# A change to a kernel

A Trainium2 kernel in raw Bass for eight cores. Each change is traced through the code before it is run; then its result is given, and at the end why.

## The inputs

From the reference program:

~~~python
D_MODEL = 2048
BATCH = 2
SEQ = 4096
DEPTH = 1
N_MEM = 256
ATT_HEAD_DIM = 128
ATT_WIDTH = D_MODEL // 2
ATT_HEADS = ATT_WIDTH // ATT_HEAD_DIM
MOBA_BLOCK = 256
MOBA_TOPK = 3
Q_CHUNK = 64
SGU_WIDTH = D_MODEL // 2
SGU_CHUNK = 128
SGU_GROUP_DIM = 128
SGU_GROUPS = SGU_WIDTH // SGU_GROUP_DIM
MEM_HEADS = 4
MEM_WIDTH = D_MODEL // 2
MEM_HEAD_DIM = MEM_WIDTH // MEM_HEADS
N_BRANCH = 3
DN_ALPHA = (2 * DEPTH) ** 0.25
DN_BETA = (8 * DEPTH) ** -0.25
LN_EPS = 1e-5
IN_WIDTHS = (ATT_WIDTH, ATT_WIDTH, ATT_WIDTH, ATT_WIDTH,
             SGU_WIDTH, SGU_WIDTH, SGU_WIDTH,
             MEM_WIDTH, MEM_WIDTH,
             N_BRANCH * D_MODEL)
def setup_inputs(seed: int = 0) -> dict:
    key = jax.random.key(seed)
    ks = jax.random.split(key, 32)
    def nrm(k, shape, fan_in, scale=1.0):
        return jax.random.normal(k, shape, jnp.float32) * (scale * fan_in ** -0.5)
    in_scales = (1.0, 1.0, DN_BETA, 1.0, DN_BETA, DN_BETA, 1.0, 1.0, 1.0, 1.0)
    w_in = jnp.concatenate([nrm(ks[10 + i], (D_MODEL, w), D_MODEL, sc)
                            for i, (w, sc) in enumerate(zip(IN_WIDTHS, in_scales))], axis=1)
    return {
        'x': jax.random.normal(ks[0], (BATCH, SEQ, D_MODEL), jnp.float32),
        'mem': jax.random.normal(ks[1], (BATCH, N_MEM, D_MODEL), jnp.float32),
        'w_in': w_in,
        'w_mem_k': nrm(ks[2], (D_MODEL, MEM_WIDTH), D_MODEL),
        'w_mem_v': nrm(ks[3], (D_MODEL, MEM_WIDTH), D_MODEL, DN_BETA),
        'w_s': nrm(ks[4], (SGU_GROUPS, SGU_CHUNK, SGU_CHUNK), SGU_CHUNK),
        'b_s': 1.0 + 0.1 * jax.random.normal(ks[5], (SGU_GROUPS, SGU_CHUNK), jnp.float32),
        'ln_v_g': 1.0 + 0.02 * jax.random.normal(ks[6], (SGU_WIDTH,), jnp.float32),
        'ln_v_b': 0.02 * jax.random.normal(ks[7], (SGU_WIDTH,), jnp.float32),
        'w_branch_attn': nrm(ks[8], (ATT_WIDTH, D_MODEL), ATT_WIDTH, DN_BETA),
        'w_branch_sgu': nrm(ks[9], (SGU_WIDTH, D_MODEL), SGU_WIDTH, DN_BETA),
        'w_branch_mem': nrm(ks[20], (MEM_WIDTH, D_MODEL), MEM_WIDTH, DN_BETA),
        'w_out': nrm(ks[21], (D_MODEL, D_MODEL), D_MODEL, DN_BETA),
        'ln_g': 1.0 + 0.02 * jax.random.normal(ks[22], (D_MODEL,), jnp.float32),
        'ln_b': 0.02 * jax.random.normal(ks[23], (D_MODEL,), jnp.float32),
    }
~~~

## The kernel

This version passes the check below. Parts that the changes do not touch are left out, as marked.

~~~python
import concourse.bass as bass
import concourse.mybir as mybir
import numpy as np
from contextlib import ExitStack
from concourse.bass_utils import run_bass_kernel_spmd
F32 = mybir.dt.float32
BF16 = mybir.dt.bfloat16
AF = mybir.ActivationFunctionType
ALU = mybir.AluOpType
AX = mybir.AxisListType
BIGM = 1.0e4
SCALE_A = 128.0 ** -0.5
# ... lines 13 to 15 left out
KB = 1024
class Sem:
    def __init__(self, handle, name, counts):
        self.handle, self.name, self.n = handle, name, 0
        self.known = counts.get(name)
        self.now = {}
    def up(self, *event, by=1):
        self.n += by
        self.now[event] = self.n
        return by
# ... lines 26 to 30 left out
    def wait_ge(self, sem, *event):
        v = sem.value(event)
        if v > self.past.get(sem.name, 0):
            self.h.wait_ge(sem.handle, v)
            self.past[sem.name] = v
class Banks:
    def __init__(self, known):
        self.known, self.now, self.emptied, self.turn = known, {}, {}, {}
    def take(self, pe, ring, tile, *emptied_by):
        i = self.turn.get(ring, 0)
        self.turn[ring] = i + 1
        bank = ring[i % len(ring)]
        for sem, *event in self.emptied.get(bank, ()):
            pe.wait_ge(sem, *event)
        self.emptied[bank] = emptied_by
        self.now[tile] = bank
        return bank
    def of(self, *tile):
        return self.known[tile] if self.known else 0
def attention_units():
    units = []
    for half in range(2):
# ... lines 53 to 65 left out
UNITS = attention_units()
NU = len(UNITS)
# ... lines 68 to 76 stand in the diff
def build(counts, places):
    nc = bass.Bass("TRN2", target_bir_lowering=False)
    di = lambda name, shape: nc.dram_tensor(name, shape, F32, kind="ExternalInput").ap()
# ... lines 80 to 97 left out
    lng_d = di("lng", [1, 2048])
    lnb_d = di("lnb", [1, 2048])
# ... lines 100 to 109 stand in the diff
        def sem(name):
            s = Sem(st.enter_context(nc.semaphore(name)), name, counts)
            sems.append(s)
            return s
# ... lines 114 to 120 stand in the diff
        trib = sbt("trib", [128, 128], BF16)
        past_s = sbt("past_s", [128, 8, 16], F32)
        pm1 = sbt("pm1", [128, 8, 16], F32)
# ... lines 124 to 131 stand in the diff
        otmp = sbt("otmp", [128, 512], F32)
        bst = sbt("bst", [128, 8, 4, 6], F32)
        mvs = sbt("mvs", [128, 8, 2], F32)
        rstd = sbt("rstd", [128, 8], F32)
        nmr = sbt("nmr", [128, 8], F32)
        PS = [st.enter_context(nc.psum_tensor("ps%d" % i, [128, 512], F32)) for i in range(8)]
        def P(kb, n, dt=BF16):
            o = int(kb * 512)
            return R_P[:, o:o + n] if dt == BF16 else R_P[:, o:o + 2 * n].bitcast(F32)
        xT = R_XT[:, :].rearrange("p (k t) -> p k t", k=16)
# ... lines 142 to 166 stand in the diff
        sm = P(48, 128, F32).rearrange("p (t n) -> p t n", t=8)
        sel = P(48.5, 128, F32).rearrange("p (t n) -> p t n", t=8)
# ... lines 169 to 178 stand in the diff
        szc = [P(8 + 4 * i, 2048).rearrange("p (c t) -> p c t", c=2) for i in range(2)]
        gate = [P(16 + 4 * i, 1024, F32) for i in range(3)]
        wbr_sb = [[P(44 + 6 * p + 2 * br, 1024).rearrange("p (k n) -> p k n", k=8) for br in range(3)] for p in range(2)]
        m0, m1 = rden[:], otmp[:]
        wo_at = [[P(0, 8192), P(28, 8192), P(72, 6144), R_XT[:, 0:8192]][q].rearrange("p (k n) -> p k n", n=512) for q in range(4)]
# ... lines 184 to 188 left out
        l_ident, l_tri, l_trilf, l_wst, l_bs, l_memT = [sem("l_" + n) for n in "ident tri trilf wst bs memT".split()]
        l_past, l_addc, l_lnvg, l_lnvb, l_lng, l_lnb = [sem("l_" + n) for n in "past addc lnvg lnvb lng lnb".split()]
        l_xo = [sem("l_xo%d" % i) for i in range(9)]
        l_vg = [[sem("l_vg%d%d" % (half, i)) for i in range(9 - half)] for half in range(2)]
        l_wk = [sem("l_wk%d" % i) for i in range(8)]
        l_va = [[sem("l_va%d%d" % (i, j)) for j in range(2)] for i in range(2)]
        l_xc = [sem("l_xc%d" % i) for i in range(2)]
        l_ws = [sem("l_ws%d" % i) for i in range(4)]
        l_kt = [sem("l_kt%d" % i) for i in range(2)]
        l_vh = [sem("l_vh%d" % i) for i in range(2)]
# ... lines 199 to 214 stand in the diff
        dve_c, dve_kv, dve_sel, dve_msk, dve_fin, dve_ln, dve_mix, dve_mem, dve_mrg, dve_o, dve_vg = [
            sem("dve_" + n) for n in "c kv sel msk fin ln mix mem mrg o vg".split()]
# ... lines 217 to 227 left out
        for i, (n, c, _) in enumerate(W):
# ... lines 229 to 234 left out
        ALL8, SCORES, SIDE, PAIR = tuple(range(8)), (4, 5, 6, 7), (4, 5, 6, 7, 3), (6, 7)
        def pool_program(h):
# ... lines 237 to 288 left out
            def load_wo(q):
                for j in range(2):
# ... lines 291 to 294 left out
                    elif q == 2:
# ... lines 296 to 298 left out
            for c in range(4):
# ... lines 300 to 306 stand in the diff
            for fc in range(1, 16):
# ... lines 308 to 310 left out
                if fc in (3, 6, 9):
                    e.wait_ge(pe_mem, "pv", 3, 1, 1)
# ... lines 313 to 316 left out
        def sp_program(h):
            e = Engine(h)
            def load_kt(hd):
                h.dma_start(out=kt_sb[hd % 2], in_=kT_d[hd]).then_inc(l_kt[hd % 2].handle, l_kt[hd % 2].up(hd, by=16))
            def load_vh(hd):
                h.dma_start(out=vh_sb[hd % 2], in_=v_d[hd]).then_inc(l_vh[hd % 2].handle, l_vh[hd % 2].up(hd, by=16))
            def load_mask(hd, g):
                if hd >= 1:
                    e.wait_ge(dve_msk, hd - 1, max(i for i, u in enumerate(UNITS) if any(k[0] == g for k, _, _ in u[2])))
                e.wait_ge(st_sel, hd)
                src = sel_d[hd].rearrange("(n t) q -> n (t q)", t=8)[2 * g:2 * g + 2, 128 * g:1024].partition_broadcast(128)
                dst = mask[:, m_off[g]:m_off[g] + 2 * m_w[g]].rearrange("p (a w) -> p a w", a=2)
                h.dma_start(out=dst, in_=src).then_inc(l_mask[g].handle, l_mask[g].up(hd, by=16))
# ... lines 330 to 332 left out
            h.dma_start(out=lnvg_b, in_=lnvg_d.partition_broadcast(128)).then_inc(l_lnvg.handle, l_lnvg.up(by=16))
            h.dma_start(out=lnvb_b, in_=lnvb_d.partition_broadcast(128)).then_inc(l_lnvb.handle, l_lnvb.up(by=16))
# ... lines 335 to 339 left out
                h.dma_start(out=kT_d[hd][:, 0:1024], in_=kso[hd % 4]).then_inc(st_ko[hd % 4].handle, st_ko[hd % 4].up(hd, by=16))
# ... lines 341 to 346 stand in the diff
                e.wait_ge(act_kv, "k", g, 6)
                e.wait_ge(dve_kv, "k", g, 7)
                p0 = 1024 + 384 * g
                h.dma_start(out=kT_d[:, :, p0:p0 + 384].rearrange("h d t -> d h t"), in_=kst[g % 2]).then_inc(st_k[g % 2].handle, st_k[g % 2].up(g, by=16))
# ... lines 351 to 356 stand in the diff
                        s.handle, s.up(g, by=16))
                    if g == 7 and half == 0:
# ... lines 359 to 365 left out
                        h.dma_start(out=bsb, in_=bs_d.partition_broadcast(128)).then_inc(l_bs.handle, l_bs.up(by=16))
                        store_sel(h, e, 0)
                        for m in range(3):
                            load_mask(0, m)
            for half in range(2):
                e.wait_ge(st_vo[half])
# ... lines 372 to 411 stand in the diff
                    for br in range(3):
                        e.wait_ge(pe_br, 15, 1, br)
                h.dma_start(out=rr[tt], in_=xown[tt]).then_inc(l_rr[tt].handle, l_rr[tt].up(tt, by=16))
                if tt == 2:
                    h.dma_start(out=lng_b, in_=lng_d.partition_broadcast(128)).then_inc(l_lng.handle, l_lng.up(by=16))
                    h.dma_start(out=lnb_b, in_=lnb_d.partition_broadcast(128)).then_inc(l_lnb.handle, l_lnb.up(by=16))
            for tt in range(8):
                sl = tt % 6
                for j, cs in enumerate(PIECES[tt]):
                    e.wait_ge(dve_o, "y", tt, j)
                    s = st_out[sl][j]
                    h.dma_start(out=out_d[tt][:, cs], in_=rr[sl][:, cs]).then_inc(s.handle, s.up(tt, by=16))
# ... lines 424 to 430 left out
        def store_sel(h, e, hd):
            e.wait_ge(dve_sel, hd, "selT")
            h.dma_start(out=sel_d[hd], in_=selT).then_inc(st_sel.handle, st_sel.up(hd, by=16))
        def pe_program(h):
# ... lines 435 to 441 left out
            for part, pairs in enumerate(VG_PARTS):
                k0, k1 = 2 * pairs[0], 2 * pairs[-1] + 1
# ... lines 444 to 479 left out
            def proj(ring, name, c, half, ks=range(16)):
                sl = slot_of[name, c]
                if ks[0] == 0:
                    e.wait_ge(l_ws[sl], name, c)
                    if name in ("q", "qc"):
                        who = (act_kv if half == 0 else dve_kv, name, c, half)
                    else:
                        who = (act_proj, name, c, half)
                    bank_of[name] = banks.take(e, ring, (name, c, half), who)
                for kc in ks:
                    i = h.matmul(PS[bank_of[name]][:, :], lhsT=ws[sl][:, kc, :], rhs=xT[:, kc, half * 512:(half + 1) * 512], start=kc == 0, stop=kc == 15)
                if ks[-1] == 15:
                    i.then_inc(pe_proj.handle, pe_proj.up(name, c, half))
# ... lines 493 to 553 left out
            def score(hd, ui):
# ... lines 555 to 557 left out
                for (g, r), x0, x1 in UNITS[ui][2]:
                    k = k_pos(g, r) * 128
                    i = h.matmul(PS[b][:, c:c + x1 - x0], lhsT=kt_sb[hd % 2][:, k:k + 128], rhs=qT[hd % 2][:, x0:x1], start=True, stop=True)
                    c += x1 - x0
                i.then_inc(pe_att.handle, pe_att.up("s", hd, ui))
            def pv(hd, ui):
                half, g, parts = UNITS[ui]
# ... lines 565 to 621 stand in the diff
                    proj(SCORES, "z", nxt, 1)
# ... lines 623 to 631 left out
            def pv_c(hc, half, mt):
# ... lines 633 to 641 left out
                i = h.matmul(PS[2][:, :], lhsT=onesb[:], rhs=p, start=mt == 0, stop=mt == 1)
                i.then_inc(pe_mem.handle, pe_mem.up("pv", hc, half, mt))
# ... lines 644 to 649 stand in the diff
                for half in range(2):
                    for mt in range(2):
                        score_c(hc, half, mt)
                        proj(SIDE, *side[half], mt)
# ... lines 654 to 687 left out
        def act_program(h):
# ... lines 689 to 700 left out
            for hd in range(8):
# ... lines 702 to 704 left out
                h.copy(out=kso[hd % 4][:, 0:512], in_=PS[banks.of("ko", hd, 0)][:, :]).then_inc(act_kv.handle, act_kv.up("ko", hd))
# ... lines 706 to 708 left out
            for half in range(2):
# ... lines 710 to 716 stand in the diff
                    e.wait_ge(pe_att, "s", hd - 2, NU - 1)
                e.wait_ge(pe_proj, "q", hd, 0)
                h.copy(out=qT[hd % 2][:, 0:512], in_=PS[banks.of("q", hd, 0)][:, :]).then_inc(act_kv.handle, act_kv.up("q", hd, 0))
            def gated(name, c, dst, func):
                for half in range(2):
                    e.wait_ge(pe_proj, name, c, half)
                    h.activation(out=dst[:, half * 512:(half + 1) * 512], in_=PS[banks.of(name, c, half)][:, :], func=func).then_inc(
                        act_proj.handle, act_proj.up(name, c, half))
            for g in range(8):
# ... lines 726 to 732 left out
                for hd in range(0, 8, 2):
# ... lines 734 to 736 left out
                    h.copy(out=kst[g % 2][:, hd, :], in_=PS[banks.of("k", g, hd)][:, 0:384]).then_inc(act_kv.handle, act_kv.up("k", g, hd))
                e.wait_ge(dve_c, "wcb")
                e.wait_ge(pe_proj, "mk", g, 1)
                h.copy(out=mkT[:, g, :], in_=PS[banks.of("mk", g)][:, 0:256]).then_inc(act_mem.handle, act_mem.up("mk", g))
# ... lines 741 to 743 left out
                h.copy(out=mvt[g % 2], in_=PS[banks.of("mv", g)][:, 0:256]).then_inc(act_mem.handle, act_mem.up("mv", g))
                for half in range(2):
                    for t in range(3):
                        if KV_ON_ACT(t, half):
# ... lines 748 to 754 stand in the diff
            gated("zg", 0, szg, AF.Silu)
            gated("u", 0, gu, AF.Gelu_apprx_tanh)
            for half in range(2):
                e.wait_ge(st_v[0][half], 6)
            gated("z", 0, sz[0], AF.Silu)
            def qc_in(c):
                hc = c // 2
                if hc >= 2:
                    e.wait_ge(pe_mem, "s", hc - 2, 1, 1)
                elif hc == 0:
                    e.wait_ge(dve_mix, 7, 1, "y")
                e.wait_ge(pe_proj, "qc", c, 0)
                h.copy(out=qc[hc % 2][:, c % 2, 0:512], in_=PS[banks.of("qc", c, 0)][:, :]).then_inc(act_kv.handle, act_kv.up("qc", c, 0))
            for hd in range(8):
                nxt = hd + 1
                for ui, (half, g, parts) in enumerate(UNITS):
# ... lines 771 to 783 stand in the diff
                e.wait_ge(dve_mix, hd, 1, "y")
                gated("zg", nxt, szg, AF.Silu)
                gated("u", nxt, gu, AF.Gelu_apprx_tanh)
                if hd >= 1:
                    e.wait_ge(dve_fin, hd - 1, 1, "y")
# ... lines 789 to 794 left out
            def exp_c(hc, half, mt):
                k = hc * 4 + half * 2 + mt
# ... lines 797 to 803 stand in the diff
            def gate_in(br, fc, half):
                if fc >= 1:
                    e.wait_ge(dve_mrg, fc - 1, half, "m%d" % br)
                e.wait_ge(pe_proj, "g%d" % br, fc, half)
# ... lines 808 to 814 stand in the diff
                c = 2 * hc + 2
# ... lines 816 to 842 left out
                h.activation(out=rstd[:, tt:tt + 1], in_=mvs[:, tt, 1:2], func=AF.Sqrt, bias=LN_EPS, scale=1.0).then_inc(act_ln.handle, act_ln.up("o", tt))
# ... lines 844 to 849 stand in the diff
                        v = gv[:, tt, half * 512:(half + 1) * 512]
# ... lines 851 to 855 left out
                        h.tensor_tensor(out=v, in0=PS[banks.of("vg", part, tt, half)][:, :], in1=v, op=ALU.add).then_inc(dve_vg.handle, dve_vg.up(part, tt, half))
# ... lines 857 to 885 left out
            for hd in range(8):
                for half in range(2):
# ... lines 888 to 895 left out
                    h.reduce_sum(out=kms[:, hd, 16 * half:16 * half + 16:4], in_=ps[:, :].rearrange("p (a b) -> p a b", a=4), axis=AX.X).then_inc(
                        dve_kv.handle, dve_kv.up("kor", hd, half))
                norm_v(hd)
            for half in range(2):
# ... lines 900 to 906 stand in the diff
                    e.wait_ge(pe_att, "s", hd - 2, NU - 1)
                e.wait_ge(pe_proj, "q", hd, 1)
                h.tensor_copy(out=qT[hd % 2][:, 512:1024], in_=PS[banks.of("q", hd, 1)][:, :]).then_inc(dve_kv.handle, dve_kv.up("q", hd, 1))
# ... lines 910 to 913 left out
            def past_scores(hd):
                up = lambda what: dve_sel.up(hd, what)
                e.wait_ge(pe_att, "sb", hd)
# ... lines 917 to 941 left out
            def turned_sel(hd):
                if hd >= 1:
                    e.wait_ge(st_sel, hd - 1)
                e.wait_ge(pe_att, "selT", hd)
                h.tensor_copy(out=selT, in_=PS[banks.of("selT", hd)][:, 0:64].bitcast(BF16)).then_inc(dve_sel.handle, dve_sel.up(hd, "selT"))
            def memory_v(c):
                e.wait_ge(pe_mem, "mvT", c)
                h.tensor_copy(out=mvv[:, :, c * 128:(c + 1) * 128], in_=PS[banks.of("mvT", c)][:, 0:128].bitcast(BF16).rearrange("p (a b) -> p a b", a=2)).then_inc(
                    dve_mem.handle, dve_mem.up("mv", c))
            for g in range(8):
                if g == 7:
                    q_in(0)
                if g < 2:
                    for i in range(4):
# ... lines 956 to 961 stand in the diff
                    if hd % 2 == 1:
# ... lines 963 to 967 left out
                    h.reduce_sum(out=kms[:, hd, 4 * g + 1:4 * g + 4], in_=ps[:, 0:384].rearrange("p (a b) -> p a b", a=3), axis=AX.X).then_inc(
                        dve_kv.handle, dve_kv.up("kr", g, hd))
                if g == 7:
# ... lines 971 to 973 left out
                    h.tensor_scalar(out=kmb[:], in0=kmt[:], scalar1=1.0 / 256.0, scalar2=None, op0=ALU.mult).then_inc(dve_kv.handle, dve_kv.up("kmb"))
                for half in range(2):
                    for t in range(3):
# ... lines 977 to 980 left out
                        if not KV_ON_ACT(t, half):
# ... lines 982 to 988 stand in the diff
            def mixed(g):
                for hb in range(2):
                    cs = slice(hb * 512, (hb + 1) * 512)
                    up = lambda what: dve_mix.up(g, hb, what)
# ... lines 993 to 998 left out
                    h.tensor_tensor(out=mtmp.rearrange("p (a b) -> p a b", a=4), in0=PS[banks.of("mix", g, hb)][:, :].rearrange("p (a b) -> p a b", a=4),
                                    in1=bsb[:, g * 128:(g + 1) * 128].unsqueeze(1).broadcast_to([128, 4, 128]), op=ALU.add).then_inc(dve_mix.handle, up("b"))
# ... lines 1001 to 1009 left out
            def seen(hd, ui):
                half, g, parts = UNITS[ui]
# ... lines 1012 to 1020 left out
                for n, ((kg, r), x0, x1) in enumerate(parts):
# ... lines 1022 to 1025 left out
                    if two:
                        v = p[:, c:c + 2 * w].rearrange("p (a b) -> p a b", a=2)
                        m = mask[:, o:o + w].unsqueeze(1).broadcast_to([128, 2, w])
                    else:
                        v, m = p[:, c:c + w], mask[:, o:o + w]
# ... lines 1031 to 1060 stand in the diff
                    e.wait_ge(pe_mem, "s", hc - 2, 1, 1)
                elif hc == 0:
                    e.wait_ge(dve_mix, 7, 1, "y")
                e.wait_ge(pe_proj, "qc", c, 1)
                h.tensor_copy(out=qc[hc % 2][:, c % 2, 512:1024], in_=PS[banks.of("qc", c, 1)][:, :]).then_inc(dve_kv.handle, dve_kv.up("qc", c, 1))
            for hd in range(8):
# ... lines 1067 to 1099 stand in the diff
                e.wait_ge(pe_mem, "pv", hc, half, 1)
                if half == 1:
                    e.wait_ge(dve_mem, hc, 0, "y1")
                elif hc >= 1:
                    e.wait_ge(dve_mem, hc - 1, 1, "y1")
                else:
                    e.wait_ge(dve_fin, 7, 1, "y")
                h.reciprocal(out=rden[:], in_=PS[2][:, :]).then_inc(dve_mem.handle, up("r"))
                e.wait_ge(dve_mem, hc, half, "r")
                for dc in range(2):
                    if dc == 1:
                        e.wait_ge(dve_mem, hc, half, "y0")
                    h.tensor_tensor(out=otmp[:], in0=PS[dc][:, :], in1=rden[:], op=ALU.mult).then_inc(dve_mem.handle, up("o%d" % dc))
# ... lines 1113 to 1141 left out
            for tt, q in O_ORDER:
                r = rr[tt % 6]
                cs = slice(q * 512, (q + 1) * 512)
# ... lines 1145 to 1166 left out
        with nc.Block() as block:
            @block.sync
            def _(h):
                sp_program(h)
            @block.scalar
            def _(h):
                act_program(h)
            @block.vector
            def _(h):
                dve_program(h)
            @block.gpsimd
            def _(h):
                pool_program(h)
            @block.tensor
            def _(h):
                pe_program(h)
        return nc, {s.name: s.now for s in sems}, banks.now
def build_program():
    _, counts, places = build({}, {})
# ... lines 1186 to 1197 left out
    _CONST.update(ident=np.eye(128, dtype=np.float32), tril=(s <= t).astype(np.float32))
# ... lines 1199 to 1246 left out
def kernel(**inputs):
# ... lines 1248 to 1253 left out
    for c in range(8):
        b, own, _ = _core_rows(c)
# ... lines 1256 to 1259 left out
~~~

## The check

Each version is built for the chip and then run in the instruction-level simulator with its race detector on. The run must end, and the outputs must be finite and agree with the reference within bounds. A version can fail by a data race, a semaphore race, a deadlock, NaN or inf, wrong values, a read of memory that it has not written, or a refusal by the build. The simulator fills memory that was never written with NaN and refuses most reads of bytes that still belong to an earlier tile.

## Change 1, to the kernel above

~~~diff
--- before.py
+++ after.py
@@ -68,9 +68,21 @@
 LAST = {half: max(i for i, u in enumerate(UNITS) if u[0] == half) for half in range(2)}
 FIRST = {half: min(i for i, u in enumerate(UNITS) if u[0] == half) for half in range(2)}
 LAG = 4
-GROUP_ENDS = (11, 23, 39)
-def group_of(ui):
-    return sum(ui > end for end in GROUP_ENDS)
+VW = 132
+def out_place(t):
+    return (2, 129 * (t // 4)) if t % 4 == 3 else (t // 4, 129 * (t % 4))
+def out_steps():
+    first, last = {}, {}
+    for ui, (half, _, parts) in enumerate(UNITS):
+        for n, (_, x0, x1) in enumerate(parts):
+            for t in range(x0 // 128, x1 // 128):
+                first.setdefault((half, out_place(t)[0]), (ui, n, t))
+                last[half, out_place(t)[0]] = (ui, n, t)
+    return set(first.values()), set(last.values())
+OUT_FIRST, OUT_LAST = out_steps()
+SIDE_0 = {ui: 2 if ui % 2 == 0 and ui < 10 else 1 for ui in range(11)}
+SIDE_1 = {ui: 2 if ui % 2 == 1 and ui < 22 else 1 for ui in range(13, 24)}
+SIDE_2 = {ui: 2 if ui < 38 else 1 for ui in range(31, 40)}
 WARM = 48
 def k_pos(g, r):
     return g if r == 0 else 8 + 3 * g + r - 1
@@ -100,10 +112,8 @@
     ident_d = di("ident", [128, 128])
     out_d = nc.dram_tensor("out", [8, 128, 2048], F32, kind="ExternalOutput").ap()
     kT_d = nc.dram_tensor("kT_scr", [8, 128, 4096], BF16).ap()
-    v_d = nc.dram_tensor("v_scr", [8, 128, 32, 128], BF16).ap()
+    v_d = nc.dram_tensor("v_scr", [8, 128, 32, VW], BF16).ap()
     sel_d = nc.dram_tensor("sel_scr", [8, 128, 128], BF16).ap()
-    den_d = nc.dram_tensor("den_scr", [8, 2, 4, 512], F32).ap()
-    rec_d = nc.dram_tensor("rec_scr", [8, 2, 512], F32).ap()
     with ExitStack() as st:
         sbt = lambda name, shape, dt: st.enter_context(nc.sbuf_tensor(name, shape, dt))
         sems = []
@@ -114,7 +124,7 @@
         banks = Banks(places)
         R_XT = sbt("R_XT", [128, 16 * KB], BF16)
         R_Y = sbt("R_Y", [128, 24 * KB], BF16)
-        R_MG = sbt("R_MG", [128, 16 * KB], BF16)
+        R_MG = sbt("R_MG", [128, 8 * KB + 2 * 32 * VW], BF16)
         R_P = sbt("R_P", [128, 42 * KB], BF16)
         identb = sbt("identb", [128, 128], BF16)
         onesb = sbt("onesb", [128, 128], BF16)
@@ -124,8 +134,7 @@
         addc = sbt("addc_s", [128, 8, 16], F32)
         kms = sbt("kms", [128, 8, 32], F32)
         kmt = sbt("kmt", [128, 8, 16], F32)
-        dq = sbt("dq", [32, 2, 4, 16], F32)
-        rq = sbt("rq", [32, 2, 2, 16], F32)
+        rsum = sbt("rsum", [128, 2, 4], F32)
         kmb = sbt("kmb", [128, 8, 16], BF16)
         wcb = sbt("wcb", [128, 8, 128], BF16)
         rden = sbt("rden", [128, 512], F32)
@@ -142,25 +151,26 @@
         Y = R_Y[:, :].rearrange("p (c t) -> p c t", c=24)
         wk_at = lambda hd: R_Y[:, (0 if hd < 4 else 8192) + hd * 2048:(0 if hd < 4 else 8192) + (hd + 1) * 2048].rearrange("p (k n) -> p k n", k=16)
         wk_sb = [wk_at(hd) for hd in range(8)]
-        wB = R_MG[:, :].rearrange("p (h k n) -> p h k n", h=2, k=16)
-        merged = R_MG[:, :].rearrange("p (c t) -> p c t", c=16)
+        wB = R_MG[:, 0:16 * KB].rearrange("p (h k n) -> p h k n", h=2, k=16)
+        merged = R_MG[:, 0:16 * KB].rearrange("p (c t) -> p c t", c=16)
         ws = [P(60 + 4 * i, 2048).rearrange("p (k n) -> p k n", k=16) for i in range(4)]
         gv = P(0, 8192, F32).rearrange("p (t c) -> p t c", t=8)
         lnvg_b, lnvb_b, vn0 = P(60, 1024, F32), P(64, 1024, F32), P(68, 1024, F32)
         wst = P(76, 1024, F32).rearrange("p (g t) -> p g t", g=8)
         trilf = P(80, 128, F32)
         kso = [P(32 + 2 * i, 1024) for i in range(4)]
-        vso = P(40, 8192).rearrange("p (h t d) -> p h t d", h=8, t=8)
+        vso = P(40, 64 * VW).rearrange("p (h t d) -> p h t d", h=8, t=8)
         xc = [P(12 * i, 6144).rearrange("p (k t) -> p k t", k=16) for i in range(2)]
         kst = [P(32 + 6 * i, 3072).rearrange("p (h t) -> p h t", h=8) for i in range(2)]
-        vst = [P(44 + 6 * i, 3072).rearrange("p (h t d) -> p h t d", h=8, t=3) for i in range(2)]
+        vst = [P(44 + 6.1875 * i, 24 * VW).rearrange("p (h t d) -> p h t d", h=8, t=3) for i in range(2)]
         memT = P(24, 4096).rearrange("p (k m) -> p k m", k=16)
         m_w = [1024 - 128 * g for g in range(8)]
         m_off = [2 * sum(m_w[:g]) for g in range(8)]
         mask = P(0, 9216)
         bsb = P(24, 1024, F32)
         mvt = [otmp[:, 128 * i:128 * i + 128].bitcast(BF16) for i in range(2)]
-        pT = [P(kb, 512) for kb in (*range(28, 40), *range(18, 22))]
+        pT = [P(kb, 512) for kb in (*range(28, 40), *range(18, 21))]
+        identf = P(21, 128, F32)
         NP = len(pT)
         gu, szg = P(40, 1024), P(42, 1024)
         sz = [P(44 + 2 * i, 1024) for i in range(2)]
@@ -169,10 +179,10 @@
         top8 = P(49, 64, F32).rearrange("p (t e) -> p t e", t=8)
         selb, selT = P(49.25, 128), P(49.5, 128)
         mtmp = P(50, 512, F32)
-        dsb = [P(52 + 2 * i, 512, F32) for i in range(2)]
-        qT = [P(56 + 2 * i, 1024) for i in range(2)]
+        otok = [P(52 + 2 * i, 512, F32).rearrange("p (t d) -> p t d", t=4) for i in range(2)]
+        qT = [P(58 - 2 * i, 1024) for i in range(2)]
         kt_sb = [R_MG[:, i * 4096:(i + 1) * 4096] for i in range(2)]
-        vh_sb = [R_MG[:, 8192 + i * 4096:8192 + (i + 1) * 4096].rearrange("p (n d) -> p n d", n=32) for i in range(2)]
+        vh_sb = [R_MG[:, 8 * KB + i * 32 * VW:8 * KB + (i + 1) * 32 * VW].rearrange("p (n d) -> p n d", n=32) for i in range(2)]
         mkT = P(76, 2048).rearrange("p (c m) -> p c m", c=8)
         mvv = P(80, 2048).rearrange("p (t c) -> p t c", t=2)
         qc = [P(kb, 2048).rearrange("p (c t) -> p c t", c=2) for kb in (40, 4)]
@@ -199,16 +209,13 @@
         l_mask = [sem("l_mask%d" % g) for g in range(8)]
         l_wbr = [[sem("l_wbr%d%d" % (p, br)) for br in range(3)] for p in range(2)]
         l_wo = [[sem("l_wo%d%d" % (q, j)) for j in range(2)] for q in range(4)]
-        l_den = [sem("l_den%d" % i) for i in range(2)]
-        l_rec = [sem("l_rec%d" % i) for i in range(2)]
+        l_identf = sem("l_identf")
         l_rr = [sem("l_rr%d" % i) for i in range(6)]
         st_ko = [sem("st_ko%d" % i) for i in range(4)]
         st_vo = [sem("st_vo%d" % i) for i in range(2)]
         st_k = [sem("st_k%d" % i) for i in range(2)]
         st_v = [[sem("st_v%d%d" % (i, j)) for j in range(2)] for i in range(2)]
         st_sel = sem("st_sel")
-        st_den = [sem("st_den%d" % i) for i in range(2)]
-        st_rec = [sem("st_rec%d" % i) for i in range(2)]
         st_out = [[sem("st_out%d%d" % (i, j)) for j in range(4 if i == 1 else 2)] for i in range(6)]
         pe_kv, pe_proj, pe_att, pe_mix, pe_mem, pe_br, pe_o = [sem("pe_" + n) for n in "kv proj att mix mem br o".split()]
         act_kv, act_proj, act_exp, act_ln, act_mem, act_vg = [sem("act_" + n) for n in "kv proj exp ln mem vg".split()]
@@ -300,7 +307,7 @@
                 stream(("qc", 2 * c), ("qc", 2 * c + 1), ("zc", 2 * c), ("zc", 2 * c + 1))
                 if c == 1:
                     e.wait_ge(dve_fin, 7, 1, "y")
-                    e.wait_ge(pe_att, "pv", 7, group_of(NU - 1))
+                    e.wait_ge(pe_att, "pv", 7, NU - 1)
                     load_wbr(0)
                     load_wbr(1)
             stream(("g0", 0), ("g1", 0), ("g2", 0))
@@ -341,6 +348,7 @@
             for half in range(2):
                 e.wait_ge(act_kv, "vo", 6 if half == 0 else 7, half)
                 e.wait_ge(dve_kv, "vo", 7 if half == 0 else 6, half)
+                e.wait_ge(dve_c, "vso ones")
                 h.dma_start(out=v_d[4 * half:4 * half + 4, :, 0:8, :].rearrange("h p n d -> p h n d"), in_=vso[:, 4 * half:4 * half + 4]).then_inc(
                     st_vo[half].handle, st_vo[half].up(by=16))
             for g in range(8):
@@ -351,6 +359,7 @@
                 for half in range(2):
                     e.wait_ge(act_kv, "v", g, 2 if half == 0 else 1, half)
                     e.wait_ge(dve_kv, "v", g, 1 if half == 0 else 2, half)
+                    e.wait_ge(dve_c, "vst ones", g % 2)
                     n0 = 8 + 3 * g
                     s = st_v[g % 2][half]
                     h.dma_start(out=v_d[4 * half:4 * half + 4, :, n0:n0 + 3, :].rearrange("h p n d -> p h n d"), in_=vst[g % 2][:, 4 * half:4 * half + 4]).then_inc(
@@ -372,40 +381,19 @@
                 for p in range(2):
                     e.wait_ge(st_v[p][half], 6 + p)
             e.wait_ge(pe_kv, "v", 7, 2, 1)
+            h.dma_start(out=identf, in_=ident_d).then_inc(l_identf.handle, l_identf.up(by=16))
             load_vh(0)
             for g in range(3, 8):
                 load_mask(0, g)
-            def turn_sums(hd, half):
-                e.wait_ge(dve_fin, hd, half, "d")
-                s = st_den[half]
-                h.dma_start(out=den_d[hd, half], in_=dsb[half][0:128:32, :]).then_inc(s.handle, s.up(hd, by=16))
-                e.wait_ge(s, hd)
-                h.dma_start(out=dq[:, half], in_=den_d[hd, half].rearrange("j (p q) -> p j q", q=16)).then_inc(l_den[half].handle, l_den[half].up(hd, by=16))
-            def hand_round(hd, half):
-                e.wait_ge(dve_fin, hd, half, "r")
-                s = st_rec[half]
-                h.dma_start(out=rec_d[hd, half:half + 1].rearrange("o (p q) -> (o p) q", q=16), in_=rq[:, half, 1]).then_inc(s.handle, s.up(hd, by=16))
-                e.wait_ge(s, hd)
-                h.dma_start(out=dsb[half], in_=rec_d[hd, half].partition_broadcast(128)).then_inc(
-                    l_rec[half].handle, l_rec[half].up(hd, by=16))
-            for hd in range(8):
+            for hd in range(7):
                 nxt = hd + 1
-                turn_sums(hd, 0)
-                if nxt < 8:
-                    if hd >= 1:
-                        e.wait_ge(pe_att, "pv", hd - 1, group_of(NU - 1))
-                    load_kt(nxt)
-                    load_vh(nxt)
-                hand_round(hd, 0)
-                turn_sums(hd, 1)
-                if nxt < 8:
-                    store_sel(h, e, nxt)
-                    for g in range(3):
-                        load_mask(nxt, g)
-                hand_round(hd, 1)
-                if nxt < 8:
-                    for g in range(3, 8):
-                        load_mask(nxt, g)
+                if hd >= 1:
+                    e.wait_ge(pe_att, "pv", hd - 1, NU - 1)
+                load_kt(nxt)
+                load_vh(nxt)
+                store_sel(h, e, nxt)
+                for g in range(8):
+                    load_mask(nxt, g)
             e.wait_ge(pe_proj, "g2", 15, 1)
             for tt in range(6):
                 if tt == 2:
@@ -565,57 +553,54 @@
                 e.wait_ge(l_vh[hd % 2], hd)
                 if ui == FIRST[half]:
                     banks.take(e, (half,), ("o", hd, half), (dve_fin, hd, half, "o"))
+                    if hd >= 1:
+                        e.wait_ge(dve_fin, hd - 1, half, "o3")
+                    elif half == 0:
+                        banks.take(e, (2,), ("o3",), (dve_fin, 7, 1, "o3"))
                 e.wait_ge(dve_msk, hd, ui)
-                first, last = ui == FIRST[half], ui == LAST[half]
-                p, base = pT[(hd * NU + ui) % NP], 512 * half
+                p = pT[(hd * NU + ui) % NP]
                 c = 0
                 for n, ((kg, r), x0, x1) in enumerate(parts):
-                    end = last and n == len(parts) - 1
-                    h.matmul(PS[half][:, x0 - base:x1 - base], lhsT=vh_sb[hd % 2][:, k_pos(kg, r), :], rhs=p[:, c:c + x1 - x0], start=first and n == 0, stop=end)
-                    c += x1 - x0
-                if ui in GROUP_ENDS:
-                    sums(hd, GROUP_ENDS.index(ui))
-            def sums(hd, group):
-                u0, u1 = GROUP_ENDS[group - 1] + 1 if group else 0, GROUP_ENDS[group]
-                half = UNITS[u0][0]
-                base = 512 * half
-                if u0 == FIRST[half]:
-                    banks.take(e, (2,), ("d", hd, half), (dve_fin, hd, half, "d"))
-                for four in range(u0, u1 + 1, 4):
-                    for n in range(4):
-                        for j in range(4):
-                            _, g, parts = UNITS[four + j]
-                            if g is None and n == 0:
-                                x0, x1, c = base, base + 512, 0
-                            elif g is not None and n < len(parts):
-                                x0, x1, c = parts[n][1], parts[n][2], sum(b - a for _, a, b in parts[:n])
-                            else:
-                                continue
-                            p = pT[(hd * NU + four + j) % NP]
-                            i = h.matmul(PS[2][32 * j:32 * j + 32, x0 - base:x1 - base], lhsT=onesb[:, 0:32], rhs=p[:, c:c + x1 - x0],
-                                         start=four == FIRST[half] and n == 0, stop=four + 3 == LAST[half] and (g is None or n == len(parts) - 1))
-                i.then_inc(pe_att.handle, pe_att.up("pv", hd, group))
-            e.wait_ge(dve_c, "ones")
+                    for t in range(x0 // 128, x1 // 128):
+                        b, o = out_place(t)
+                        i = h.matmul(PS[b][:, o:o + 129], lhsT=p[:, c:c + 128], rhs=vh_sb[hd % 2][:, k_pos(kg, r), 0:129],
+                                     start=(ui, n, t) in OUT_FIRST, stop=(ui, n, t) in OUT_LAST)
+                        c += 128
+                i.then_inc(pe_att.handle, pe_att.up("pv", hd, ui))
+            def turn_out(ring, hd, half):
+                e.wait_ge(l_identf)
+                e.wait_ge(dve_fin, hd, half, "o")
+                e.wait_ge(dve_fin, hd, half, "o3")
+                b = banks.take(e, ring, ("oT", hd, half), (dve_fin, hd, half, "y"))
+                for t in range(4):
+                    i = h.transpose(out=PS[b][:, t * 128:(t + 1) * 128], in_=otok[half][:, t, :], identity=identf)
+                i.then_inc(pe_att.handle, pe_att.up("oT", hd, half))
+            def spread(ring, name, c, half, counts, ui):
+                if ui in counts:
+                    k0 = sum(n for u, n in counts.items() if u < ui)
+                    proj(ring, name, c, half, range(k0, k0 + counts[ui]))
             for hd in range(8):
                 nxt = hd + 1
                 early, late = (("q", nxt), ("zg", nxt)) if nxt < 8 else (("qc", 0), ("qc", 1))
                 for ui in range(NU):
                     score(hd, ui)
-                    if ui < 4:
-                        proj((3,), *early, 0, range(4 * ui, 4 * ui + 4))
-                    elif 6 <= ui < 22:
-                        proj((3,), *early, 1, range(ui - 6, ui - 5))
-                    elif ui == 27 and nxt < 8:
+                    spread((3,), *early, 0, SIDE_0, ui)
+                    spread((3,), *early, 1, SIDE_1, ui)
+                    spread((3,), *late, 0, SIDE_2, ui)
+                    if ui == 28 and nxt < 8:
                         block_scores((3,), nxt)
                     if ui >= LAG:
                         pv(hd, ui - LAG)
+                    if ui == 11 and hd >= 1:
+                        turn_out(SCORES, hd - 1, 1)
+                    if ui == 25:
+                        turn_out(SCORES, hd, 0)
                 for n in range(LAG):
-                    proj(SCORES, *late, 0, range(4 * n, 4 * n + 4))
+                    proj(SCORES, *late, 1, range(4 * n, 4 * n + 4))
                     pv(hd, NU - LAG + n)
-                proj(SCORES, *late, 1)
                 if nxt < 8:
+                    proj(SCORES, "u", nxt, 0)
                     transpose_sel(SCORES, nxt)
-                    proj(SCORES, "u", nxt, 0)
                     mix(SCORES, nxt)
                     proj(SCORES, "u", nxt, 1)
                     proj(SCORES, "z", nxt, 0)
@@ -644,6 +629,8 @@
             for c in range(2):
                 proj(SIDE, "zc", c, 0)
                 proj(SIDE, "zc", c, 1)
+                if c == 0:
+                    turn_out(SIDE, 7, 1)
             for hc in range(4):
                 c = 2 * hc + 2
                 side = [("qc", c), ("qc", c + 1), ("zc", c), ("zc", c + 1)] if hc < 3 else [("g0", 0), ("g1", 0), ("g2", 0)]
@@ -710,7 +697,7 @@
                 for tt in range(8):
                     if KV_ON_ACT(tt, half):
                         e.wait_ge(pe_kv, "vo", tt, half)
-                        h.copy(out=vso[:, 4 * half:4 * half + 4, tt, :], in_=PS[banks.of("vo", tt, half)][:, :].rearrange("p (a b) -> p a b", a=4)).then_inc(
+                        h.copy(out=vso[:, 4 * half:4 * half + 4, tt, 0:128], in_=PS[banks.of("vo", tt, half)][:, :].rearrange("p (a b) -> p a b", a=4)).then_inc(
                             act_kv.handle, act_kv.up("vo", tt, half))
             def q_in(hd):
                 if hd >= 2:
@@ -748,7 +735,7 @@
                             if g >= 2:
                                 e.wait_ge(st_v[g % 2][half], g - 2)
                             e.wait_ge(pe_kv, "v", g, t, half)
-                            h.copy(out=vst[g % 2][:, 4 * half:4 * half + 4, t, :], in_=PS[banks.of("v", g, t, half)][:, :].rearrange("p (a b) -> p a b", a=4)).then_inc(
+                            h.copy(out=vst[g % 2][:, 4 * half:4 * half + 4, t, 0:128], in_=PS[banks.of("v", g, t, half)][:, :].rearrange("p (a b) -> p a b", a=4)).then_inc(
                                 act_kv.handle, act_kv.up("v", g, t, half))
             e.wait_ge(st_k[0], 6)
             e.wait_ge(st_k[1], 7)
@@ -771,13 +758,16 @@
                     w = sum(x1 - x0 for _, x0, x1 in parts)
                     k = hd * NU + ui
                     if k >= NP:
-                        e.wait_ge(pe_att, "pv", (k - NP) // NU, group_of((k - NP) % NU))
+                        e.wait_ge(pe_att, "pv", (k - NP) // NU, (k - NP) % NU)
                     e.wait_ge(pe_att, "s", hd, ui)
                     h.activation(out=pT[k % NP][:, 0:w], in_=PS[banks.of("s", hd, ui)][:, 0:w], func=AF.Exp, scale=SCALE_A).then_inc(
                         act_exp.handle, act_exp.up(hd, ui))
-                    if ui == 3 and nxt < 8:
+                    if ui == 10 and nxt < 8:
+                        if nxt == 1:
+                            for half in range(2):
+                                e.wait_ge(st_v[1][half], 7)
                         q_in(nxt)
-                    if ui == 3 and nxt == 8:
+                    if ui == 10 and nxt == 8:
                         qc_in(0)
                 if nxt == 8:
                     break
@@ -797,7 +787,7 @@
                 if k >= 8:
                     e.wait_ge(pe_mem, "pv", hc - 2, half, mt)
                 else:
-                    e.wait_ge(pe_att, "pv", 7, group_of(NU - 1))
+                    e.wait_ge(pe_att, "pv", 7, NU - 1)
                 e.wait_ge(pe_mem, "s", hc, half, mt)
                 h.activation(out=pT[k % 8], in_=PS[banks.of("sc", hc, half, mt)][:, :], func=AF.Exp, scale=SCALE_C).then_inc(
                     act_mem.handle, act_mem.up(hc, half, mt))
@@ -808,7 +798,7 @@
                 h.activation(out=gate[br][:, half * 512:(half + 1) * 512], in_=PS[banks.of("g%d" % br, fc, half)][:, :], func=AF.Sigmoid).then_inc(
                     act_proj.handle, act_proj.up("g%d" % br, fc, half))
             qc_in(1)
-            e.wait_ge(pe_att, "pv", 7, group_of(NU - 1))
+            e.wait_ge(pe_att, "pv", 7, NU - 1)
             zc_in(0)
             zc_in(1)
             for hc in range(4):
@@ -844,6 +834,7 @@
         def dve_program(h):
             e = Engine(h)
             h.memset(onesb[:], 1.0).then_inc(dve_c.handle, dve_c.up("ones"))
+            h.memset(vso[:, :, :, 128:VW], 1.0).then_inc(dve_c.handle, dve_c.up("vso ones"))
             for part in range(1, 5):
                 for half in range(2):
                     for tt in range(8):
@@ -900,7 +891,7 @@
                 for tt in range(8):
                     if not KV_ON_ACT(tt, half):
                         e.wait_ge(pe_kv, "vo", tt, half)
-                        h.tensor_copy(out=vso[:, 4 * half:4 * half + 4, tt, :], in_=PS[banks.of("vo", tt, half)][:, :].rearrange("p (a b) -> p a b", a=4)).then_inc(
+                        h.tensor_copy(out=vso[:, 4 * half:4 * half + 4, tt, 0:128], in_=PS[banks.of("vo", tt, half)][:, :].rearrange("p (a b) -> p a b", a=4)).then_inc(
                             dve_kv.handle, dve_kv.up("vo", tt, half))
             def q_in(hd):
                 if hd >= 2:
@@ -956,6 +947,7 @@
                         e.wait_ge(st_ko[i], 4 + i)
                     for half in range(2):
                         e.wait_ge(st_vo[half])
+                    h.memset(vst[g][:, :, :, 128:VW], 1.0).then_inc(dve_c.handle, dve_c.up("vst ones", g))
                 for hd in range(8):
                     ps = PS[banks.of("k", g, hd)]
                     e.wait_ge(pe_kv, "k", g, hd)
@@ -982,7 +974,7 @@
                             if g >= 2:
                                 e.wait_ge(st_v[g % 2][half], g - 2)
                             e.wait_ge(pe_kv, "v", g, t, half)
-                            h.tensor_copy(out=vst[g % 2][:, 4 * half:4 * half + 4, t, :], in_=PS[banks.of("v", g, t, half)][:, :].rearrange("p (a b) -> p a b", a=4)).then_inc(
+                            h.tensor_copy(out=vst[g % 2][:, 4 * half:4 * half + 4, t, 0:128], in_=PS[banks.of("v", g, t, half)][:, :].rearrange("p (a b) -> p a b", a=4)).then_inc(
                                 dve_kv.handle, dve_kv.up("v", g, t, half))
                         if g == 7 and (t, half) == (0, 1):
                             turned_sel(0)
@@ -1031,30 +1023,26 @@
                     c += 2 * w if two else w
                     end = c == sum(b - a for _, a, b in parts)
                     h.tensor_tensor(out=v, in0=v, in1=m, op=ALU.mult).then_inc(dve_msk.handle, dve_msk.up(hd, ui) if end else dve_msk.up(hd, ui, n))
-            def take_sums(hd, half):
-                e.wait_ge(pe_att, "pv", hd, group_of(LAST[half]))
+            def divide(hd, half):
+                up = lambda what: dve_fin.up(hd, half, what)
+                o3 = 129 * half
+                e.wait_ge(pe_att, "pv", hd, LAST[half])
+                h.reciprocal(out=rsum[:, half, 0:3], in_=PS[half][:, 128:387:129]).then_inc(dve_fin.handle, up("r"))
+                h.reciprocal(out=rsum[:, half, 3:4], in_=PS[2][:, o3 + 128:o3 + 129]).then_inc(dve_fin.handle, up("r3"))
                 if hd >= 1:
-                    e.wait_ge(dve_fin, hd - 1, half, "o")
-                h.tensor_copy(out=dsb[half], in_=PS[2][:, :]).then_inc(dve_fin.handle, dve_fin.up(hd, half, "d"))
-            def invert_sums(hd, half):
-                if hd >= 1:
-                    e.wait_ge(st_rec[half], hd - 1)
-                e.wait_ge(l_den[half], hd)
-                h.reduce_sum(out=rq[:, half, 0], in_=dq[:, half].rearrange("p j q -> p q j"), axis=AX.X).then_inc(dve_fin.handle, dve_fin.up(hd, half, "q"))
-                e.wait_ge(dve_fin, hd, half, "q")
-                h.reciprocal(out=rq[:, half, 1], in_=rq[:, half, 0]).then_inc(dve_fin.handle, dve_fin.up(hd, half, "r"))
-            def finish(hd, half):
+                    e.wait_ge(pe_att, "oT", hd - 1, half)
+                e.wait_ge(dve_fin, hd, half, "r")
+                h.tensor_tensor(out=otok[half][:, 0:3, :], in0=PS[half][:, 0:387].rearrange("p (t d) -> p t d", t=3)[:, :, 0:128],
+                                in1=rsum[:, half, 0:3].unsqueeze(2).broadcast_to([128, 3, 128]), op=ALU.mult).then_inc(dve_fin.handle, up("o"))
+                e.wait_ge(dve_fin, hd, half, "r3")
+                h.tensor_scalar(out=otok[half][:, 3, :], in0=PS[2][:, o3:o3 + 128], scalar1=rsum[:, half, 3:4], scalar2=None, op0=ALU.mult).then_inc(
+                    dve_fin.handle, up("o3"))
+            def gate_out(hd, half):
                 cs = slice(half * 512, half * 512 + 512)
-                e.wait_ge(pe_att, "pv", hd, group_of(LAST[half]))
-                e.wait_ge(l_rec[half], hd)
-                if half == 1:
-                    e.wait_ge(dve_fin, hd, 0, "y")
-                elif hd >= 1:
-                    e.wait_ge(dve_fin, hd - 1, 1, "y")
-                h.tensor_tensor(out=otmp[:], in0=PS[half][:, :], in1=dsb[half], op=ALU.mult).then_inc(dve_fin.handle, dve_fin.up(hd, half, "o"))
-                e.wait_ge(dve_fin, hd, half, "o")
                 e.wait_ge(act_proj, "z", hd, 1)
-                h.tensor_tensor(out=Y[:, hd, cs], in0=otmp[:], in1=sz[hd % 2][:, cs], op=ALU.mult).then_inc(dve_fin.handle, dve_fin.up(hd, half, "y"))
+                e.wait_ge(pe_att, "oT", hd, half)
+                h.tensor_tensor(out=Y[:, hd, cs], in0=PS[banks.of("oT", hd, half)][:, :], in1=sz[hd % 2][:, cs], op=ALU.mult).then_inc(
+                    dve_fin.handle, dve_fin.up(hd, half, "y"))
             def qc_in(c):
                 hc = c // 2
                 if hc >= 2:
@@ -1067,33 +1055,32 @@
                 nxt = hd + 1
                 for ui in range(NU):
                     seen(hd, ui)
-                    if ui == LAST[0] + LAG:
-                        take_sums(hd, 0)
-                    if ui == 22 and nxt < 8:
+                    if ui == 1 and hd >= 1:
+                        divide(hd - 1, 1)
+                    if ui == 11 and hd >= 1:
+                        gate_out(hd - 1, 1)
+                    if ui == 17:
+                        divide(hd, 0)
+                    if ui == 24 and nxt < 8:
                         q_in(nxt)
-                    if ui == 22 and nxt == 8:
+                    if ui == 24 and nxt == 8:
                         qc_in(0)
-                    if ui == 10 and hd >= 1:
-                        finish(hd - 1, 1)
+                    if ui == 26:
+                        gate_out(hd, 0)
                     if nxt < 8:
-                        if ui == 36:
+                        if ui == 29:
                             past_scores(nxt)
                         elif ui == 38:
                             three_best(nxt)
                         elif ui == 39:
                             seen_blocks(nxt)
-                invert_sums(hd, 0)
-                take_sums(hd, 1)
                 if nxt < 8:
                     turned_sel(nxt)
-                else:
-                    qc_in(1)
-                finish(hd, 0)
-                invert_sums(hd, 1)
-                if nxt < 8:
                     mixed(nxt)
                 else:
-                    finish(hd, 1)
+                    divide(hd, 1)
+                    qc_in(1)
+                    gate_out(hd, 1)
             def finish_c(hc, half):
                 hs = slice(half * 512, (half + 1) * 512)
                 up = lambda what: dve_mem.up(hc, half, what)
~~~

### Trace

Step 1. The hunks in order.
- Constants: `GROUP_ENDS` goes. `VW`, `out_place`, `out_steps` and the `SIDE_*` counts come.
- DRAM: `v_d` gets rows of 132. `den_d` and `rec_d` go.
- SBUF: `R_MG` grows to 16640 elements. `dq` and `rq` go, and `rsum` comes.
- Views: `vso`, `vst`, `vh_sb` widen. `pT` loses one slot to `identf`, `dsb` becomes `otok`, `qT` is swapped.
- Semaphores: `l_identf` comes; `l_den`, `l_rec`, `st_den`, `st_rec` go.
- SP: waits for the ones columns, the `identf` load, no sum round trips.
- PE: `pv` gives [token, 129] blocks in PS[0], PS[1], PS[2]. `turn_out` and `spread` are new.
- ACT and DVE: copies go to `0:128`. `q_in` moves. `divide` and `gate_out` replace the old finish.

Step 2. Space. `R_MG` gains 512 B per partition. `dq` (512 B) and `rq` (256 B) leave, and `rsum` adds 32 B, so the total falls. `vst[1]` starts at 44 + 6.1875 = 50.1875 KB, which is 3168 = 24·132 elements after `vst[0]`, and ends at 56.375. `vso` spans 40 to 56.5. `pT` uses 18 to 21, and `identf` uses 21 to 21.5. Nothing collides by layout alone.

Step 3. Does qT[1], now at 56 to 58, overwrite the tail of `vst[1]`? ACT writes the first half of it, 56 to 57, for head 1. `if nxt == 1:` waits `st_v[1][half], 7` for both halves first. DVE writes 57 to 58, outside the tail. `otok` at 52 to 56 is first written after `pv`, which needs `load_vh(0)`, which SP issues after its waits on `st_v`. Both are closed.

Step 4. Who writes column 128 of `v_d`? `memset(vso[:, :, :, 128:VW])` counts "vso ones", and SP waits for it. `memset(vst[g]...)` for g = 0 and 1 follows the waits on `st_ko` and `st_vo`; SP waits "vst ones", g % 2. Copies touch only 0:128, so the ones last through all eight groups. `vh_sb[..., 0:129]` therefore reads written bytes.

Step 5. Side counts. SIDE_0: units 0, 2, 4, 6, 8 give 2 and six others give 1, total 16. SIDE_1: 13, 15, 17, 19, 21 give 10 and six others 6, total 16. SIDE_2: 31 to 37 give 14, plus 2, total 16. Bank 3 is taken at 0, 13, 28 and 31; its emptiers are ACT's `q_in` at 10, DVE's `q_in` at 24, `past_scores` at 29 and, after the units, ACT's `gated("zg", nxt)`. Each emptier needs only PE work issued earlier, so no cycle appears.

Step 6. `turn_out`. At PE unit 25 it waits for `divide(hd, 0)`, which DVE runs after unit 17. Its score bank is next taken at unit 29, waiting for "y" from `gate_out` after DVE unit 26, whose score is already issued. At unit 11 the same holds, with reuse at 15. Head 7, half 1 is turned after `zc` 0; `gate_out(7, 1)` waits for it, and DVE's `qc_in(1)` comes earlier on that queue. The operands are fp32, and `identf` is waited for through `l_identf`. This closes.

Step 7. Accumulation flags. `start` is set once per (half, bank). In bank 2, half 0 uses columns 0:129 and half 1 uses 129:258. Half 1's start clears the written-bits of the whole bank, as the Trainium skill's page on PSUM states, but not the data. Half 0's last `pv` is already issued on PE, and matmuls complete in order, so its sums stand. In banks 0 and 1 three blocks share one start, and the others find clear bits and overwrite. The values are right.

Step 8. Is a read of bank 2 ordered against the writes of the other half? The unit list is partly left out, but the old lines fix its shape: `GROUP_ENDS` (11, 23, 39), each group taking its half from its first unit, and `take_sums(hd, 0)` at `LAST[0] + LAG`. Together with divide at 17 and the lag of 4, LAST[0] is 11 and FIRST[1] is 12. Half 1's units reach token tile 7, since its past blocks span 512 columns, and `out_place(7)` is (2, 129).

DVE: `divide(hd, 0)` waits `pe_att "pv", hd, LAST[half]`, that is unit 11, then runs `in_=PS[2][:, o3 + 128:o3 + 129]` and `in0=PS[2][:, o3:o3 + 128]` with o3 = 0.

PE: `pv(hd, 12)` runs at PE unit 16. Its waits are `l_vh`, the bank take on ring (1,), for hd >= 1 `dve_fin, hd - 1, half, "o3"` with half = 1, and `dve_msk, hd, 12`. None names (hd, 0, "o3"). For hd = 0, half 1, the `elif half == 0` branch is skipped, so nothing concerns bank 2 at all.

Step 9. Might a mask wait supply the order? DVE issues divide after `seen(hd, 17)`. `dve_msk` of 18 comes behind it, so `pv(18)` is ordered after the divide. `pv(12)` to `pv(17)` wait on counts raised before it. Those six units may write PS[2] columns 129:258 on all 128 partitions while DVE reads columns 0:129 there. DVE reaches divide having finished unit 17, and PE at the same time has pv(12) to pv(17) ready to issue, so overlap is the normal schedule.

Step 10. The other direction. `divide(hd - 1, 1)` runs after `seen(hd, 1)` and reads PS[2] at 129:258. `pv(hd, 0)` and `pv(hd, 1)` wait for `dve_fin, hd - 1, 0, "o3"` and for `dve_msk` of 0 and 1, both earlier than that divide. They write PS[2] columns 0:129. This is unordered again.

Step 11. Disjoint columns do not help: the Trainium skill's PSUM page says a TensorE write and a VectorE read in one bank and quadrant at once collide whatever the columns, and asks for guarding by bank. The removed code had `banks.take(e, (2,), ("d", hd, half), (dve_fin, hd, half, "d"))` for each half; its replacement takes bank 2 once.

Step 12. The rest. `rsum` is rewritten only after `pv` of the new head, which waited for "o" and "o3" of the old one. `otok` rewrites wait for "oT" of the head before. SP's shorter loop keeps `pe_att "pv", hd - 1, NU - 1` before reloading K and V. These close.

Step 13. Weighing. Values, space and progress look sound. The one open fault is bank 2, shared by two halves with no wait between PE's writes for one and DVE's reads for the other, first met in head 0 around unit 12 to 17. Whether the detector judges by bank or by bytes is the remaining doubt. The forecast is a data race in the form of a PSUM bank conflict.

Verdict before the run: it fails with a data race (chance of passing: 32 in 100).

### Result

The version failed with a data race.

~~~text
PsumBankConflict: PSUM bank conflict (core 0): DVE READ(ps2) and the earlier PE WRITE(ps2) both use PSUM bank 2, partitions 0-31, and nothing orders them: the earlier instruction is PE instruction #3141 and engine DVE is only synchronized with PE instructions through #3116.
Prior Instruction I-8398 :  PE Matmult out=[dt.float32@ps2_set+129:[[512, 128], [1, 129]]] in=[dt.bfloat16@R_MG_set+9644:[[16640, 128], [1, 129]], dt.bfloat16@R_P_set+15232:[[43008, 128], [1, 128]]] start_tensor_calc=False stop_tensor_calc=False tile_size=(128, 128) tile_position=(0, 0)  update:S[pe_att]++1
Current Instruction I-2530 : DVE Reciprocal out=[dt.float32@rsum_set+3:[[8, 128], [1, 1]]] in=[dt.float32@ps2_set+128:[[512, 128], [1, 1]]]  update:S[dve_fin]++1
~~~

## Trying a fix

Steps 8 to 10 found it. PE #3141 writes `ps2+129`, a half-1 block, while DVE's "r3" reciprocal reads `ps2+128` for half 0, synchronized only through #3116. Bank 2 needs a handover both ways; divide at 17 would deadlock with it, so it moves to `LAST[0] + LAG`.

~~~diff
--- before.py
+++ after.py
@@ -554,7 +554,9 @@
                 if ui == FIRST[half]:
                     banks.take(e, (half,), ("o", hd, half), (dve_fin, hd, half, "o"))
-                    if hd >= 1:
-                        e.wait_ge(dve_fin, hd - 1, half, "o3")
-                    elif half == 0:
+                    if half == 1:
+                        e.wait_ge(dve_fin, hd, 0, "o3")
+                    elif hd >= 1:
+                        e.wait_ge(dve_fin, hd - 1, 1, "o3")
+                    else:
                         banks.take(e, (2,), ("o3",), (dve_fin, 7, 1, "o3"))
                 e.wait_ge(dve_msk, hd, ui)
@@ -1060,5 +1062,5 @@
                     if ui == 11 and hd >= 1:
                         gate_out(hd - 1, 1)
-                    if ui == 17:
+                    if ui == LAST[0] + LAG:
                         divide(hd, 0)
                     if ui == 24 and nxt < 8:
~~~

Each half now starts its `pv` only after the other half's "o3", the last bank 2 read. PE issues score 15 and `pv(hd, 11)` before it blocks at `pv(hd, 12)`, so DVE can reach the divide; `divide(hd - 1, 1)` needs only score 1, issued before `pv(hd, 0)`. No count or space changes. The risk is a fault in left-out lines or in the fp32 transposes, which the first stop hid. Chance of passing: 77 in 100.

The patched version passed the check.

The pass confirms that the two waits and the earlier divide close the conflict without deadlock; the patched version was not run on a chip. It cures the fault and gives up overlap: half 1's first `pv` now waits for half 0's divide. No run tested a hunk alone. "Each half" omits head 0's half 0, and "needs only score 1" omits the divide's waits on `pv` and "oT". LAST[0] = 11 is inferred, and the lines by which `seen` waits for its score, on which the deadlock argument rests, are left out.

## Why change 1 failed

The deciding rule is on the Trainium skill's PSUM page: a TensorE write and a VectorE read in one bank and quadrant conflict even at disjoint columns. Before the change, bank 2 was taken anew for each half, guarded by `(dve_fin, hd, half, "d")`. On a chip an overlap raises `PSUM_COLLISION` and can corrupt the read.

The trace in hindsight. Steps 8 and 11 hold and decided it. Step 9 is false for `pv(12)`. PE issues it at unit 16, ahead of `score(hd, 17)`, which `seen(hd, 17)` needs, so it is done before the divide. The racing units are the five from 13 to 17.

Step 2 is false in "Nothing collides by layout alone". `qT[1]` at 56 to 58 overlaps `vst[1]`, which ends at 56.375, as step 3 then treats. `identf` at 21 to 21.5 lies inside `xc[1]` (12 to 24), and its load is held by `e.wait_ge(pe_kv, "v", 7, 2, 1)`.

The result settles step 13's doubt: for a PE write and a DVE read in PSUM, the detector judges by bank and partitions, not bytes. Step 8 inferred the shape of the unit list, whose lines are partly left out, from the removed lines.

Step 10's reverse race was not reported, since the run stopped at the first conflict. The patched version orders it too, by the wait for (hd - 1, 1, "o3") before half 0's first `pv`.

To carry over. When two accumulations come to share a PSUM bank on the same 32-partition quadrant, whatever their columns, check that each one's matmuls are ordered, before or after, with the VectorE or ScalarE reads of the other. Then check that an added wait does not depend on work that the waiting queue issues later.
